# A change to a kernel

A Trainium2 kernel in Tile. Each change is traced through the code before it is run; then its result is given, and at the end why.

## The inputs

From the reference program:

~~~python
D_MODEL = 2048
BATCH = 1
SEQ = 256
DEPTH = 1
MIX_WIDTH = D_MODEL
POOL_WIDTH = MIX_WIDTH // 2
POOL_WINDOWS = (2, 4, 8, 16)
POOL_GROUP = POOL_WIDTH // len(POOL_WINDOWS)
ATTN_WIDTH = MIX_WIDTH - POOL_WIDTH
HEAD_DIM = 128
N_HEADS = ATTN_WIDTH // HEAD_DIM
DILATED_PATTERNS = ((128, 1), (512, 4), (2048, 16))
MAX_WINDOW = max(w for w, _ in DILATED_PATTERNS)
Q_BLOCK = 128
IN_WIDTH = POOL_WIDTH + 3 * ATTN_WIDTH
D_FF = 4 * D_MODEL
NORM_EPS = 1e-6
N_MEM = 256
D_MIX = D_MODEL
D_DELTA = D_MIX // 2
D_CONV = D_MIX - D_DELTA
DN_HEADS = 8
DN_HEAD_DIM = D_DELTA // DN_HEADS
DN_CONV_W = 4
DN_CHUNK = 64
CF_CONV_W = 31
XA_HEADS = 4
XA_HEAD_DIM = D_MODEL // XA_HEADS
D_FF_2 = 4 * D_MODEL
EPS = 1e-6
D_IN = 4 * D_DELTA + 2 * DN_HEADS + 2 * D_CONV
_drawn_inputs = setup_inputs
def setup_inputs(seed=0):
    out = dict(first_inputs(seed))
    for name, value in second_inputs(seed + 1).items():
        if name != "x":
            out[name + "_2"] = value
    return out
def setup_inputs(seed=0):
    import zlib
    import numpy as np
    out = dict(_drawn_inputs(seed))
    spreads = {}
    factors = {'norm_mix_g_2': 3.596,
     'dn_norm_g_2': 8.0,
     'cf_dw_b_2': 3.221,
     'cf_ln_g_2': 20.3,
     'cf_ln_b_2': 23.556,
     'norm_xa_g_2': 8.0,
     'norm_mem_g_2': 8.0,
     'norm_mlp_g_2': 12.62,
     'norm_final_g_2': 22.649}
    for name, (base, spread) in spreads.items():
        noise = np.random.default_rng([zlib.crc32(name.encode()), seed]).standard_normal(out[name].shape)
        drawn = base * np.exp(spread * noise) if base else spread * noise
        out[name] = __import__('jax').numpy.asarray(drawn.astype(out[name].dtype))
    for name, factor in factors.items():
        out[name] = (out[name] * factor).astype(out[name].dtype)
    return out
~~~

## The kernel

This version passes the check below.

~~~python
import math
from contextlib import ExitStack
import numpy as np
import concourse.bacc as bacc
import concourse.bass as bass
import concourse.tile as tile
from concourse import mybir
from concourse.bass_utils import run_bass_kernel_spmd
F32 = mybir.dt.float32
F32R = mybir.dt.float32r
I32 = mybir.dt.int32
AF = mybir.ActivationFunctionType
ALU = mybir.AluOpType
AX = mybir.AxisListType
D = 2048
T = 256
KT = D // 128
EPS = 1e-6
HEADS = 8
WINDOWS = (2, 4, 8, 16)
PATTERNS = ((128, 1), (512, 4), (2048, 16))
SLOPES = [2.0 ** (-8.0 * (h + 1) / HEADS) for h in range(HEADS)]
NEG = -1.0e30
NT = 10
NB = 7
NRAW = 4
MEM_LAG = 11
RSQRT_SEED = 0x5F3759DF
VEC_COLS = [
    ("g_mix", 16), ("pool_scale", 8), ("g_pool", 8), ("g_attn", 8), ("g_mlp", 16),
    ("g_fin", 16), ("g_mix2", 16), ("g_dn", 1), ("cf_b", 8), ("ln_g", 8), ("ln_b", 8),
    ("g_xa", 16), ("g_mem", 16), ("g_mlp2", 16), ("g_fin2", 16),
    ("dn_w", 96), ("cf_w", 248), ("a_log", 8), ("dt_bias", 8),
]
VEC_OFF = {}
_o = 0
for _n, _w in VEC_COLS:
    VEC_OFF[_n] = (_o, _w)
    _o += _w
NVEC = _o
CON_COLS = [
    ("ident", 128), ("dist", 384), ("logc", 384), ("tri", 128), ("mid", 128),
    ("after", 128), ("causal", 128), ("winv", 16),
]
CON_OFF = {}
_o = 0
for _n, _w in CON_COLS:
    CON_OFF[_n] = (_o, _w)
    _o += _w
NCON = _o
def shape_constants():
    p = np.arange(128)
    c = np.zeros((128, NCON), np.float32)
    def put(name, v):
        o, w = CON_OFF[name]
        c[:, o:o + w] = v
    put("ident", np.eye(128))
    d0 = p[:, None] - p[None, :]
    d1 = 128 + p[:, None] - np.arange(256)[None, :]
    d = np.concatenate([d0, d1], axis=1)
    cnt = sum(((d >= 0) & (d <= w) & (d % s == 0)).astype(int) for w, s in PATTERNS)
    put("dist", np.where(cnt > 0, d, 0))
    put("logc", np.where(cnt > 0, np.log(np.maximum(cnt, 1)), NEG))
    s, t = p[:, None], p[None, :]
    put("tri", s <= t)
    put("mid", ((s >= 64) & (s <= t)).astype(int) - ((s < 64) & (s > t)).astype(int))
    put("after", s > t)
    put("causal", np.where(s <= t, 0.0, NEG))
    put("winv", np.broadcast_to(1.0 / (np.arange(16) + 1.0), (128, 16)))
    return c
def build(ctx, tc, a):
    nc = tc.nc
    PSUM = bass.MemoryType.PSUM
    cp = ctx.enter_context(tc.tile_pool(name="cp", bufs=1))
    wp = ctx.enter_context(tc.tile_pool(name="wp", bufs=3))
    p2 = ctx.enter_context(tc.tile_pool(name="p2", bufs=57))
    tp = ctx.enter_context(tc.tile_pool(name="tp", bufs=3))
    mm = ctx.enter_context(tc.tile_pool(name="mm", bufs=4, space=PSUM))
    sm = ctx.enter_context(tc.tile_pool(name="sm", bufs=4, space=PSUM))
    dp = ctx.enter_context(tc.tile_pool(name="dp", bufs=1, space=bass.MemoryType.DRAM))
    vec = cp.tile([128, NVEC], F32, name="vec")
    con = cp.tile([128, NCON], F32, name="con")
    ones = cp.tile([128, 1], F32, name="ones")
    avg = cp.tile([128, 128], F32, name="avg")
    def V(name, i=None, n=1):
        o, w = VEC_OFF[name]
        if i is None:
            return vec[:, o:o + w]
        return vec[:, o + i:o + i + n]
    def C(name):
        o, w = CON_OFF[name]
        return con[:, o:o + w]
    ident = C("ident")
    def big(dt=F32, name="b"):
        return p2.tile([128, 512], dt, name=name, tag="p2")
    class Packed:
        def __init__(self, n, name):
            self.t = [big(F32, name) for _ in range((n + 1) // 2)]
        def __getitem__(self, i):
            return self.t[i // 2][:, (i % 2) * 256:(i % 2) * 256 + 256]
    def tmp(name="t", w=256, dt=F32):
        return tp.tile([128, w], dt, name=name, tag="t", bufs=NT)
    def bg(name, w=256):
        return tp.tile([128, w], F32, name=name, tag="bg", bufs=NB)
    def long(name):
        return tp.tile([128, 256], F32, name=name, tag="long", bufs=8)
    def tiny(w, tag="y", bufs=8):
        return tp.tile([128, w], F32, name=tag, tag=f"{tag}{w}", bufs=bufs)
    def psum(name="ps"):
        return sm.tile([128, 512], F32, name=name, tag="sm")
    def mul(out, x, y, eng=None):
        (eng or nc.vector).tensor_mul(out, x, y)
    def add(out, x, y, eng=None):
        (eng or nc.vector).tensor_add(out, x, y)
    def stt(out, x, s, y, op0, op1):
        nc.vector.scalar_tensor_tensor(out=out, in0=x, scalar=s, in1=y, op0=op0, op1=op1)
    share = {"every": 0, "n": 0}
    def wload(src, parts=1, hook=None):
        raw = wp.tile([128, 1024], F32, name="raw", tag="raw", bufs=NRAW)
        hi = wp.tile([128, 1024], F32R, name="wH", tag="wH", bufs=3)
        lo = wp.tile([128, 1024], F32R, name="wL", tag="wL", bufs=3)
        n = 1024 // parts
        for i in range(parts):
            c = slice(i * n, i * n + n)
            nc.sync.dma_start(out=raw[:, c], in_=src[:, c])
            if hook:
                hook()
            nc.scalar.copy(hi[:, c], raw[:, c])
            share["n"] += 1
            eng = nc.gpsimd if share["every"] and share["n"] % share["every"] == 0 else nc.vector
            eng.tensor_sub(lo[:, c], raw[:, c], hi[:, c].bitcast(F32))
        return hi, lo
    def split(src, scale=None, name="a"):
        t = big(F32R, name)
        if scale is None:
            nc.scalar.copy(t[:, :256], src)
            nc.vector.tensor_sub(t[:, 256:], src, t[:, :256].bitcast(F32))
        else:
            nc.scalar.activation(t[:, :256], src, AF.Copy, scale=scale)
            stt(t[:, 256:], src, scale, t[:, :256].bitcast(F32), ALU.mult, ALU.subtract)
        return t
    def halves(ps, p=128):
        c = tmp("c")
        nc.scalar.copy(c[:p], ps[:p, 256:])
        s = tmp("s")
        add(s[:p], ps[:p, :256], c[:p])
        return s
    class Queue:
        def __init__(self, width):
            self.width, self.todo, self.active = width, [], []
        def put(self, task):
            self.todo.append(task)
        def step(self):
            while self.todo and len(self.active) < self.width:
                if self.todo[0] is None:
                    if self.active:
                        break
                    self.todo.pop(0)
                    continue
                self.active.append(self.todo.pop(0))
            for g in list(self.active):
                if next(g, STOP) is STOP:
                    self.active.remove(g)
        def drain(self):
            while self.todo or self.active:
                self.step()
    STOP = object()
    queues = []
    def pump():
        for q in queues:
            q.step()
    def gemm_f(W, groups, at, evac, first=None, hook=None):
        nkg = len(at) // 8
        for group in groups:
            ps = {f: mm.tile([128, 512], F32, name="mm", tag="mm") for f in group}
            for kg in range(nkg):
                for f in group:
                    hi, lo = wload(W(f, kg), 4 if hook and f == group[0] and kg == 0 else 1, hook)
                    for k in range(8):
                        x = at[kg * 8 + k]
                        start = kg == 0 and k == 0
                        last = kg == nkg - 1 and k == 7
                        w = slice(k * 128, k * 128 + 128)
                        nc.tensor.matmul(ps[f], lhsT=hi[:, w], rhs=x, start=start, stop=False)
                        nc.tensor.matmul(ps[f][:, :256], lhsT=lo[:, w], rhs=x[:, :256],
                                         start=False, stop=last)
            if first:
                first()
            first = hook = None
            for f in group:
                evac(f, ps[f])
                pump()
    def gemm_t(W, ns, at, evac):
        for n in ns:
            ps = [mm.tile([128, 512], F32, name="mt", tag="mm") for _ in range(2)]
            for kg in range(8):
                hi, lo = wload(W(n, kg))
                for k in range(2):
                    x = at[kg * 2 + k]
                    first = kg == 0 and k == 0
                    last = kg == 7 and k == 1
                    w = slice(k * 512, k * 512 + 512)
                    for t in range(2):
                        xh = x[:, t * 128:t * 128 + 128]
                        xl = x[:, 256 + t * 128:256 + t * 128 + 128]
                        nc.tensor.matmul(ps[t], lhsT=xh, rhs=hi[:, w], start=first, stop=False)
                        nc.tensor.matmul(ps[t], lhsT=xh, rhs=lo[:, w], start=False, stop=False)
                        nc.tensor.matmul(ps[t], lhsT=xl, rhs=hi[:, w], start=False, stop=last)
                if kg % 2 == 1 and kg < 7:
                    pump()
            for t in range(2):
                evac(n, t, ps[t])
            pump()
    def rsqrt(v, w):
        r = tiny(w, "r")
        ri = r.bitcast(I32)
        nc.vector.tensor_scalar(out=ri, in0=v.bitcast(I32), scalar1=1, scalar2=None,
                                op0=ALU.logical_shift_right)
        nc.vector.tensor_scalar(out=ri, in0=ri, scalar1=-1, scalar2=RSQRT_SEED,
                                op0=ALU.mult, op1=ALU.add)
        h = tiny(w, "h")
        nc.vector.tensor_scalar(out=h, in0=v, scalar1=-0.5, scalar2=None, op0=ALU.mult)
        t = tiny(w, "t")
        for _ in range(3):
            mul(t, r, r)
            mul(t, t, h)
            stt(r, t, 1.5, r, ALU.add, ALU.mult)
        return r
    class Stat:
        def __init__(self):
            self.acc = long("acc")
            self.n = 0
        def add_sq(self, src, scale=1.0, eng=None):
            if self.n == 0:
                nc.scalar.activation(self.acc, src, AF.Square, scale=scale)
            else:
                q = bg("sq")
                nc.scalar.activation(q, src, AF.Square, scale=scale)
                add(self.acc, self.acc, q, eng or nc.gpsimd)
            self.n += 1
        def mean(self, n, eps=EPS):
            ps = psum()
            for t in range(2):
                nc.tensor.matmul(ps[:, t:t + 1], lhsT=self.acc[:, t * 128:t * 128 + 128], rhs=ones,
                                 start=True, stop=True)
            v = tiny(2, "v")
            nc.vector.tensor_scalar(out=v, in0=ps[:, :2], scalar1=1.0 / n, scalar2=eps,
                                    op0=ALU.mult, op1=ALU.add)
            return v
        def rstd(self, n):
            return rsqrt(self.mean(n), 2)
    def bcast(r):
        ps = psum()
        for t in range(2):
            nc.tensor.matmul(ps[:, t * 128:t * 128 + 128], lhsT=r[:, t:t + 1].to_broadcast([128, 128]),
                             rhs=ident, start=True, stop=True)
        b = long("rb")
        nc.scalar.copy(b, ps[:, :256])
        return b
    X = Packed(KT, "X")
    nc.sync.dma_start(out=vec[:, :16], in_=a["vec"][:, :16])
    nc.vector.memset(ones, 1.0)
    nc.vector.memset(avg, 1.0 / 1024.0)
    def load_x(i):
        nc.sync.dma_start(out=X.t[i], in_=a["xT"][:, i])
        for k in (2 * i, 2 * i + 1):
            at[k] = split(X[k], V("g_mix", k))
    def start_loads(n):
        if n == 0:
            load_x(1)
        elif n == 1:
            load_x(2)
        elif n == 2:
            load_x(3)
        elif n == 4:
            for i in range(4, 8):
                load_x(i)
        elif n == 6:
            nc.sync.dma_start(out=con, in_=a["con"])
            nc.sync.dma_start(out=vec[:, 16:], in_=a["vec"][:, 16:])
            load_pool()
    at = [None] * KT
    load_x(0)
    st = Stat()
    norm = {}
    def first_stats():
        for k in range(KT):
            st.add_sq(X[k], eng=nc.vector)
        norm["r"] = st.rstd(D)
        norm["b"] = bcast(norm["r"])
    pw = [big(F32, "pw") for _ in range(4)]
    def load_pool():
        for g in range(4):
            nc.sync.dma_start(out=pw[g], in_=a["pool_w"][:, g, :])
    stp = Stat()
    yp = Packed(8, "yp")
    dcur = []
    def evac_u(f, ps):
        s = halves(ps)
        u = big(F32, "u")
        nc.gpsimd.memset(u[:, :16], 0.0)
        mul(u[:, 16:272], s, norm["b"])
        cur = u
        g = f // 2
        for j in range(g + 1):
            sh = 1 << j
            nxt = big(F32, "us")
            lo = 2 * sh - 1
            add(nxt[:, lo:272], cur[:, lo:272], cur[:, lo - sh:272 - sh], nc.gpsimd)
            cur = nxt
        w = WINDOWS[g]
        d = tmp("d")
        stt(d, cur[:, 16:272], 1.0 / w, u[:, 16:272], ALU.mult, ALU.subtract)
        e = tiny(16, "e", 3)
        mul(e[:, :w], cur[:, 16:16 + w], C("winv")[:, :w])
        nc.vector.tensor_sub(d[:, :w], e[:, :w], u[:, 16:16 + w])
        dcur.append(d)
        if f % 2 == 1:
            for o in range(2):
                po = psum()
                for c in range(2):
                    nc.tensor.matmul(po[:, :256], lhsT=pw[g][:, c * 256 + o * 128:c * 256 + o * 128 + 128],
                                     rhs=dcur[c], start=c == 0, stop=c == 1)
                i = g * 2 + o
                nc.scalar.activation(yp[i], po[:, :256], AF.Copy, scale=V("pool_scale", i))
                stp.add_sq(yp[i])
            dcur.clear()
    count = iter(range(99))
    gemm_f(lambda f, kg: a["w_in_f"][f, kg], [[0, 1, 2, 3]] + [[f] for f in range(4, 8)], at, evac_u,
           first_stats, lambda: start_loads(next(count)))
    ymix = [None] * 16
    def norm_out(raw, gname, st, base):
        rb = bcast(st.rstd(1024))
        yield
        for i in range(8):
            y = bg("yn")
            stt(y, raw[i], V(gname, i), rb, ALU.mult, ALU.mult)
            ymix[base + i] = split(y)
            if i % 2:
                yield
    qk, pts = {}, {}
    ya = Packed(8, "ya")
    sta = Stat()
    attn_q = Queue(2)
    queues.append(attn_q)
    attn_q.put(norm_out(yp, "g_pool", stp, 0))
    def attention(h):
        q, k = qk[h][:, :256], qk[h][:, 256:]
        t = big(F32, "at")[:, :384]
        stt(t, C("dist"), -SLOPES[h], C("logc"), ALU.mult, ALU.add)
        ps = psum()
        nc.tensor.matmul(ps[:, :128], lhsT=q[:, :128], rhs=k[:, :128], start=True, stop=True)
        nc.tensor.matmul(ps[:, 128:384], lhsT=q[:, 128:], rhs=k, start=True, stop=True)
        stt(t, ps[:, :384], 128.0 ** -0.5, t, ALU.mult, ALU.add)
        m = tiny(2, "m")
        nc.vector.reduce_max(m[:, 0:1], t[:, :128], axis=AX.X)
        nc.vector.reduce_max(m[:, 1:2], t[:, 128:], axis=AX.X)
        nm = tiny(2, "nm")
        nc.vector.tensor_scalar(out=nm, in0=m, scalar1=-1.0, scalar2=None, op0=ALU.mult)
        l = tiny(2, "l")
        nc.scalar.activation(t[:, :128], t[:, :128], AF.Exp, bias=nm[:, 0:1], accum_out=l[:, 0:1])
        nc.scalar.activation(t[:, 128:], t[:, 128:], AF.Exp, bias=nm[:, 1:2], accum_out=l[:, 1:2])
        nc.vector.reciprocal(l, l)
        nc.scalar.activation(t[:, :128], t[:, :128], AF.Copy, scale=l[:, 0:1])
        nc.scalar.activation(t[:, 128:], t[:, 128:], AF.Copy, scale=l[:, 1:2])
        yield
        pt = psum()
        for j in range(3):
            nc.tensor.transpose(pt[:, j * 128:j * 128 + 128], t[:, j * 128:j * 128 + 128], ident)
        pts[h] = big(F32, "apt")
        nc.vector.tensor_copy(pts[h][:, :384], pt[:, :384])
    def attn_out(h, v):
        c = slice((h % 4) * 128, (h % 4) * 128 + 128)
        po = psum()
        nc.tensor.matmul(po[:, :256], lhsT=v[0][:, c], rhs=pts[h][:, :256], start=True, stop=False)
        nc.tensor.matmul(po[:, 128:256], lhsT=v[1][:, c], rhs=pts[h][:, 256:384], start=False, stop=True)
        nc.scalar.copy(ya[h], po[:, :256])
        sta.add_sq(ya[h])
    def evac_qk(f, ps):
        h, is_k = f % 8, f >= 16
        s = halves(ps)
        if not is_k:
            qk[h] = big(F32, "qk")
        o = 256 if is_k else 0
        mul(qk[h][:, o:o + 256], s, norm["b"])
        if is_k:
            attn_q.put(attention(h))
    order = [[f] for h in range(8) for f in (8 + h, 16 + h)]
    gemm_f(lambda f, kg: a["w_in_f"][f, kg], order, at, evac_qk)
    vt = [None, None]
    def evac_v(n, t, ps):
        vt[t] = big(F32, "v")
        nc.scalar.activation(vt[t], ps, AF.Copy, scale=norm["r"][:, t:t + 1])
        if t == 1:
            if n == 1:
                attn_q.drain()
            for h in range(4 * n, 4 * n + 4):
                attn_out(h, vt)
    gemm_t(lambda n, kg: a["w_in_t"][n, kg], range(2), at, evac_v)
    attn_q.put(norm_out(ya, "g_attn", sta, 8))
    attn_q.drain()
    SPLIT4 = [[0, 1, 2, 3]] + [[f] for f in range(4, 16)]
    ALLF = [[f] for f in range(16)]
    def residual(gain, rb=None, after=None):
        st = Stat()
        nxt = [None] * KT
        def evac(f, ps):
            s = halves(ps)
            if rb is not None:
                mul(s, s, rb)
            add(X[f], X[f], s)
            if gain is not None:
                nxt[f] = split(X[f], gain(f))
            st.add_sq(X[f])
            if after is not None:
                after(f)
        return evac, nxt, st
    ev, at, st = residual(lambda f: V("g_mlp", f))
    gemm_f(lambda f, kg: a["w_out_f"][f, kg], SPLIT4, ymix, ev)
    def mlp(w1, w2, at, st, gain, after=None, before=None):
        r = st.rstd(D)
        rr = tiny(2, "rr")
        mul(rr, r, r)
        rb = bcast(rr)
        for half in range(2):
            hid = []
            def evac_up(f, ps):
                s = halves(ps)
                q = tmp("t")
                stt(q, s, 0.0, s, ALU.max, ALU.mult)
                hid.append(split(q, name="h"))
            def evac_add(f, ps):
                s = halves(ps)
                mul(s, s, rb)
                add(X[f], X[f], s)
            gemm_f(lambda f, kg: a[w1][half * 32 + f, kg], [[f] for f in range(32)], at, evac_up)
            if half == 0:
                ev = evac_add
            else:
                ev, nxt, st2 = residual(gain, rb, after)
            if half == 1 and before:
                before()
            gemm_f(lambda f, kg: a[w2][f, half * 4 + kg], ALLF, hid, ev)
        return nxt, st2
    gg = cp.tile([128, 16], F32, name="gg")
    mul(gg, V("g_fin"), V("g_mix2"))
    stg = Stat()
    xs = dp.tile([8, 128, 512], F32, name="xs")
    def after_first(f):
        stg.add_sq(X[f], V("g_fin", f))
        if f % 2:
            nc.sync.dma_start(out=xs[f // 2], in_=X.t[f // 2])
    ba_w = {}
    def load_ba():
        w = long("wba")
        nc.sync.dma_start(out=w, in_=a["w_ba"])
        wb = ba_w["w"] = big(F32R, "wb").rearrange("p (k c) -> p k c", k=KT)
        w3 = w.rearrange("p (k c) -> p k c", k=KT)
        nc.scalar.copy(wb[:, :, 0:16], w3)
        nc.vector.tensor_sub(wb[:, :, 16:32], w3, wb[:, :, 0:16].bitcast(F32))
    at, st = mlp("w_up_f", "w_down_f", at, st, lambda f: gg[:, f:f + 1], after_first, load_ba)
    wb = ba_w["w"]
    r1 = st.rstd(D)
    m2 = stg.mean(D, 0.0)
    v2 = tiny(2, "v2")
    mul(v2, r1, r1)
    mul(v2, v2, m2)
    nc.vector.tensor_scalar(out=v2, in0=v2, scalar1=EPS, scalar2=None, op0=ALU.add)
    r2 = rsqrt(v2, 2)
    mul(r2, r2, r1)
    r1b = bcast(r1)
    cb = bcast(r2)
    half_w = cp.tile([128, 345], F32, name="half_w")
    o = VEC_OFF["dn_w"][0]
    nc.vector.tensor_scalar(out=half_w[:, :344], in0=vec[:, o:o + 344], scalar1=0.5, scalar2=None,
                            op0=ALU.mult)
    nc.vector.tensor_scalar(out=half_w[:, 344:345], in0=V("g_dn"), scalar1=0.5, scalar2=None,
                            op0=ALU.mult)
    hln = cp.tile([128, 16], F32, name="hln")
    o = VEC_OFF["ln_g"][0]
    nc.vector.tensor_scalar(out=hln, in0=vec[:, o:o + 16], scalar1=0.5, scalar2=None, op0=ALU.mult)
    def keep(name, w=16):
        return cp.tile([128, w], F32, name=name)
    def v28(x):
        return x.rearrange("p (t h) -> p t h", t=2)
    def ts(out, x, s1, s2, o0, o1=None):
        if o1 is None:
            nc.vector.tensor_scalar(out=out, in0=x, scalar1=s1, scalar2=None, op0=o0)
        else:
            nc.vector.tensor_scalar(out=out, in0=x, scalar1=s1, scalar2=s2, op0=o0, op1=o1)
    baT = long("baT")
    def project_ba():
        ps = mm.tile([128, 512], F32, name="mba", tag="mm")
        for k in range(KT):
            nc.tensor.matmul(ps[:16], lhsT=wb[:, k, 0:16], rhs=at[k], start=k == 0, stop=False)
            nc.tensor.matmul(ps[:16, :256], lhsT=wb[:, k, 16:32], rhs=at[k][:, :256], start=False,
                             stop=k == KT - 1)
        s = halves(ps, 16)
        mul(baT[:16], s[:16], cb[:16])
    beta, gmid, eg = keep("beta"), keep("gmid"), keep("eg", 32)
    Dt = [big(F32, "Dt") for _ in range(4)]
    def gates():
        ps = psum()
        for t in range(2):
            nc.tensor.transpose(ps[:, t * 16:t * 16 + 16], baT[:16, t * 128:t * 128 + 128], ident[:16, :16])
        ba = keep("ba", 32)
        nc.vector.tensor_copy(ba, ps[:, :32])
        b3 = ba.rearrange("p (t c) -> p t c", t=2)
        nc.scalar.activation(v28(beta), b3[:, :, 0:8], AF.Tanh, scale=0.5)
        ts(beta, beta, 0.5, 0.5, ALU.mult, ALU.add)
        y, e, z, z2, pl, gl = (keep(n) for n in ("y", "e", "z", "z2", "pl", "gl"))
        for t in range(2):
            add(y[:, t * 8:t * 8 + 8], b3[:, t, 8:16], V("dt_bias"))
        nc.scalar.activation(e, y, AF.Abs)
        nc.scalar.activation(e, e, AF.Exp, scale=-1.0)
        ts(z, e, 2.0, None, ALU.add)
        nc.vector.reciprocal(z, z)
        mul(z, z, e)
        mul(z2, z, z)
        ts(pl, z2, 1.0 / 17.0, 1.0 / 15.0, ALU.mult, ALU.add)
        for n in (13, 11, 9, 7, 5, 3, 1):
            mul(pl, pl, z2)
            ts(pl, pl, 1.0 / n, None, ALU.add)
        mul(pl, pl, z)
        ts(y, y, 0.0, None, ALU.max)
        stt(y, pl, 2.0, y, ALU.mult, ALU.add)
        ea = keep("ea", 8)
        nc.scalar.activation(ea, V("a_log"), AF.Exp)
        for t in range(2):
            stt(gl[:, t * 8:t * 8 + 8], y[:, t * 8:t * 8 + 8], -1.0, ea, ALU.mult, ALU.mult)
        yield
        ps = psum()
        nc.tensor.matmul(ps[:, 0:16], lhsT=C("mid"), rhs=gl, start=True, stop=True)
        nc.tensor.matmul(ps[:, 16:32], lhsT=C("tri"), rhs=gl, start=True, stop=True)
        nc.tensor.matmul(ps[:, 32:48], lhsT=C("after"), rhs=gl, start=True, stop=True)
        nc.vector.tensor_copy(gmid, ps[:, 0:16])
        nc.scalar.activation(eg, ps[:, 16:48], AF.Exp)
        for b in (0, 2, 1, 3):
            if b < 2:
                yield
            ps = psum()
            for j in range(4):
                u = b * 4 + j
                nc.tensor.matmul(ps[:, j * 128:j * 128 + 128],
                                 lhsT=gmid[:, u:u + 1].to_broadcast([128, 128]), rhs=ident,
                                 start=True, stop=True)
            for j in range(4):
                u = b * 4 + j
                c = slice(j * 128, j * 128 + 128)
                stt(Dt[b][:, c], ps[:, c], gmid[:, u:u + 1], C("causal"), ALU.subtract, ALU.add)
            nc.scalar.activation(Dt[b], Dt[b], AF.Exp)
    delta_q = Queue(3)
    queues.append(delta_q)
    X = Packed(KT, "X2")
    def reload_x():
        for f in range(16):
            if f % 2 == 0:
                nc.sync.dma_start(out=X.t[f // 2], in_=xs[f // 2])
            g = bg("xg")
            nc.scalar.activation(g, X[f], AF.Copy, scale=V("g_fin", f))
            mul(X[f], g, r1b, nc.gpsimd)
            if f % 4 == 3:
                yield
    kq, vT = {}, {}
    MT = [big(F32, "MT") for _ in range(4)]
    AT = [big(F32, "AT") for _ in range(4)]
    kd = [big(F32, "kd") for _ in range(2)]
    vtk = [big(F32, "vtk") for _ in range(4)]
    hs = [keep(f"hs{h}") for h in range(8)]
    def U(tiles, u):
        return tiles[u // 4][:, (u % 4) * 128:(u % 4) * 128 + 128]
    def unit(h, t):
        return t * 8 + h
    def prep(h):
        pv = psum()
        for t in range(2):
            nc.tensor.transpose(pv[:, t * 128:t * 128 + 128], vT[h][:, t * 128:t * 128 + 128], ident)
        ps = psum()
        for j in range(4):
            nc.tensor.transpose(ps[:, j * 128:j * 128 + 128], kq[h][:, j * 128:j * 128 + 128], ident)
        ss = tiny(4, "ss")
        for j in range(4):
            q = bg("sqt", 128)
            nc.scalar.activation(q, ps[:, j * 128:j * 128 + 128], AF.Square, accum_out=ss[:, j:j + 1])
        ts(ss, ss, EPS, None, ALU.add)
        r = rsqrt(ss, 4)
        H = hs[h]
        nc.vector.tensor_copy(H[:, 0:4], r)
        mul(H[:, 4:6], v28(beta)[:, :, h], r[:, 0:2])
        mul(H[:, 6:8], H[:, 4:6], r[:, 0:2])
        mul(H[:, 8:10], ss[:, 0:2], r[:, 0:2])
        mul(H[:, 10:11], r[:, 0:1], eg[:, 16 + h:17 + h])
        ts(H[:, 11:12], eg[:, 8 + h:9 + h], -1.0, None, ALU.mult)
        ts(H[:, 12:14], r[:, 2:4], 128.0 ** -0.5, None, ALU.mult)
        nc.scalar.activation(U(kd, h), ps[:, 0:128], AF.Copy, scale=H[:, 10:11])
        for t in range(2):
            nc.scalar.activation(U(vtk, unit(h, t)), pv[:, t * 128:t * 128 + 128], AF.Copy,
                                 scale=H[:, 8 + t:9 + t])
        yield
        sc = psum()
        view = kq[h].rearrange("p (j c) -> p j c", j=2)
        for t in range(2):
            nc.tensor.matmul(sc[:, t * 256:t * 256 + 256], lhsT=kq[h][:, t * 128:t * 128 + 128],
                             rhs=view[:, :, t * 128:t * 128 + 128], start=True, stop=True)
        for t in range(2):
            u = unit(h, t)
            stt(U(MT, u), sc[:, t * 256:t * 256 + 128], H[:, 6 + t:7 + t], U(Dt, u), ALU.mult, ALU.mult)
            stt(U(AT, u), sc[:, t * 256 + 128:t * 256 + 256], H[:, t:t + 1], U(Dt, u), ALU.mult, ALU.mult)
    def evac_qkv(f, ps):
        kind, h = f // 8, f % 8
        s = halves(ps)
        x = tmp("xc")
        mul(x, s, cb, nc.gpsimd)
        yv = tmp("yc")
        nc.scalar.activation(yv, x, AF.Copy, scale=half_w[:, f * 4 + 3:f * 4 + 4])
        for j in range(1, 4):
            stt(yv[:, j:], x[:, :256 - j], half_w[:, f * 4 + 3 - j:f * 4 + 4 - j], yv[:, j:],
                ALU.mult, ALU.add)
        th = tmp("th")
        nc.scalar.activation(th, yv, AF.Tanh)
        if kind == 0:
            kq[h] = big(F32, "kq")
            out = kq[h][:, 256:]
        elif kind == 1:
            out = kq[h][:, :256]
        else:
            out = vT[h] = tp.tile([128, 256], F32, name="vT", tag="vT", bufs=3)
        stt(out, th, 1.0, yv, ALU.add, ALU.mult)
        if kind == 2:
            delta_q.put(prep(h))
    order = [[j * 8 + h] for h in range(8) for j in range(3)]
    w_qkvz = lambda f, kg: a["w_qkvz_f"][f, kg]
    gemm_f(w_qkvz, order[:1], at, evac_qkv, project_ba)
    delta_q.put(gates())
    gemm_f(w_qkvz, order[1:], at, evac_qkv)
    XA = [big(F32, "XA") for _ in range(2)]
    XB = [big(F32, "XB") for _ in range(4)]
    ymix = [None] * 16
    zs = Packed(8, "zs")
    def invert():
        for x in XA + XB:
            nc.gpsimd.memset(x, 0.0)
        db = dp.tile([4, 16, 32, 32], F32, name="db")
        for i in range(4):
            for b in range(4):
                nc.sync.dma_start(
                    out=db[i, b * 4:b * 4 + 4].rearrange("u s c -> s u c"),
                    in_=MT[b].rearrange("p (u c) -> p u c", u=4)[32 * i:32 * i + 32, :, 32 * i:32 * i + 32])
        tb = tp.tile([64, 1024], F32, name="tb", tag="inv", bufs=2)
        nc.sync.dma_start(out=tb, in_=db.rearrange("i u s c -> (i u) (s c)"))
        xb = tp.tile([64, 1024], F32, name="xb", tag="inv", bufs=2)
        nc.gpsimd.memset(xb, 0.0)
        nc.gpsimd.memset(xb[:, 0:1024:33], 1.0)
        t3 = tb.rearrange("p (s c) -> p s c", s=32)
        x3 = xb.rearrange("p (c s) -> p c s", c=32)
        yield
        for j in range(31):
            n = 31 - j
            w = bg("fs")[:64]
            w3 = w[:, :n * (j + 1)].rearrange("p (i s) -> p i s", i=n)
            mul(w3, t3[:, j, j + 1:32].unsqueeze(2).to_broadcast([64, n, j + 1]),
                x3[:, j, 0:j + 1].unsqueeze(1).to_broadcast([64, n, j + 1]))
            nc.vector.tensor_sub(x3[:, j + 1:32, 0:j + 1], x3[:, j + 1:32, 0:j + 1], w3)
            if j % 16 == 15:
                yield
        dx = dp.tile([4, 16, 32, 32], F32, name="dx")
        nc.sync.dma_start(out=dx.rearrange("i u c s -> (i u) (c s)"), in_=xb)
        xav = [x.rearrange("p (u s) -> p u s", u=8) for x in XA]
        xbv = [x.rearrange("p (u s) -> p u s", u=4) for x in XB]
        for i in range(4):
            o = (i % 2) * 32
            for b in range(2):
                nc.sync.dma_start(out=xav[b][32 * i:32 * i + 32, :, o:o + 32],
                                    in_=dx[i, b * 8:b * 8 + 8].rearrange("u c s -> c u s"))
        for i in range(4):
            o = (i % 2) * 32
            for b in range(4):
                nc.vector.transpose(xbv[b][32 * i:32 * i + 32, :, 32 * i:32 * i + 32],
                                    xav[b // 2][32 * i:32 * i + 32, (b % 2) * 4:(b % 2) * 4 + 4, o:o + 32])
        yield
        pairs = ((0, 32), (64, 96))
        mtv = [x.rearrange("p (u c) -> p u c", u=4) for x in MT]
        xa = [xav[b // 2][:, (b % 2) * 4:(b % 2) * 4 + 4, :] for b in range(4)]
        Ps = [None] * 4
        for b in range(4):
            p1 = psum()
            for l, g in pairs:
                for u in range(4):
                    nc.tensor.matmul(p1[g:g + 32, u * 32:u * 32 + 32], lhsT=mtv[b][l:l + 32, u, g:g + 32],
                                     rhs=xa[b][l:l + 32, u, 0:32], start=True, stop=True)
            Ps[b] = bg("ip")
            for l, g in pairs:
                nc.scalar.copy(Ps[b][g:g + 32, :128], p1[g:g + 32, :128])
        yield
        for b in range(4):
            pp, P, xt = psum(), Ps[b], xbv[b]
            for l, g in pairs:
                for u in range(4):
                    c = slice(u * 32, u * 32 + 32)
                    nc.tensor.matmul(pp[g:g + 32, c], lhsT=xt[g:g + 32, u, g:g + 32], rhs=P[g:g + 32, c],
                                     start=True, stop=True)
                    c2 = slice(128 + u * 32, 128 + u * 32 + 32)
                    nc.tensor.matmul(pp[l:l + 32, c2], lhsT=P[g:g + 32, c], rhs=xt[g:g + 32, u, g:g + 32],
                                     start=True, stop=True)
            pv = pp.rearrange("p (x u c) -> p x u c", x=4, u=4)
            for l, g in pairs:
                ts(xa[b][g:g + 32, :, 0:32], pv[g:g + 32, 0], -1.0, None, ALU.mult)
                ts(xt[l:l + 32, :, g:g + 32], pv[l:l + 32, 1], -1.0, None, ALU.mult)
        yield
        for b in range(4):
            p3 = psum()
            for u in range(4):
                nc.tensor.matmul(p3[64:128, u * 64:u * 64 + 64], lhsT=mtv[b][0:64, u, 64:128],
                                 rhs=xa[b][0:64, u, 0:64], start=True, stop=True)
            Ps[b] = bg("ip")
            nc.scalar.copy(Ps[b][64:128], p3[64:128, :256])
        yield
        for b in range(4):
            p4 = psum()
            for u in range(4):
                nc.tensor.matmul(p4[0:64, u * 64:u * 64 + 64], lhsT=Ps[b][64:128, u * 64:u * 64 + 64],
                                 rhs=xbv[b][64:128, u, 64:128], start=True, stop=True)
            ts(xbv[b][0:64, :, 64:128], p4[0:64, :256].rearrange("p (u c) -> p u c", u=4), -1.0, None,
               ALU.mult)
    def chain(h):
        u0, u1 = unit(h, 0), unit(h, 1)
        H = hs[h]
        ps = psum()
        nc.tensor.matmul(ps[:, :128], lhsT=U(XB, u0), rhs=U(vtk, u0), start=True, stop=True)
        W = big(F32, "W")
        U0, S, ot = W[:, 0:128], W[:, 128:256], W[:, 256:512]
        R, U1 = U0, S
        nc.scalar.activation(U0, ps[:, :128], AF.Copy, scale=H[:, 4:5])
        yield
        s1 = psum()
        nc.tensor.matmul(s1[:, :128], lhsT=U(kd, h), rhs=U0, start=True, stop=True)
        nc.tensor.matmul(s1[:, 128:256], lhsT=U(AT, u0), rhs=U0, start=True, stop=True)
        nc.vector.tensor_copy(S, s1[:, :128])
        nc.scalar.copy(ot[:, :128], s1[:, 128:256])
        yield
        zq = psum()
        nc.tensor.matmul(zq[:, :128], lhsT=kq[h][:, 128:256], rhs=S, start=True, stop=True)
        nc.tensor.matmul(zq[:, 128:256], lhsT=kq[h][:, 384:512], rhs=S, start=True, stop=True)
        stt(R, zq[:, :128], H[:, 11:12], U(vtk, u1), ALU.mult, ALU.add)
        nc.scalar.activation(ot[:, 128:], zq[:, 128:256], AF.Copy, scale=eg[:, u1:u1 + 1])
        yield
        ps = psum()
        nc.tensor.matmul(ps[:, :128], lhsT=U(XB, u1), rhs=R, start=True, stop=True)
        nc.scalar.activation(U1, ps[:, :128], AF.Copy, scale=H[:, 5:6])
        yield
        o = psum()
        nc.tensor.matmul(o[:, :128], lhsT=U(AT, u1), rhs=U1, start=True, stop=True)
        add(ot[:, 128:], o[:, :128], ot[:, 128:])
        so = tiny(2, "so")
        for t in range(2):
            q = bg("sqt", 128)
            nc.scalar.activation(q, ot[:, t * 128:t * 128 + 128], AF.Square, accum_out=so[:, t:t + 1])
        rq = H[:, 12:14]
        mul(so, so, rq)
        mul(so, so, rq)
        ts(so, so, 1.0 / 128.0, EPS, ALU.mult, ALU.add)
        F = rsqrt(so, 2)
        mul(F, F, rq)
        for t in range(2):
            ts(ot[:, t * 128:t * 128 + 128], ot[:, t * 128:t * 128 + 128], F[:, t:t + 1], None, ALU.mult)
        yield
        pt = psum()
        for t in range(2):
            nc.tensor.transpose(pt[:, t * 128:t * 128 + 128], ot[:, t * 128:t * 128 + 128], ident)
        yo = bg("yo")
        stt(yo, pt[:, :256], half_w[:, 344:345], zs[h], ALU.mult, ALU.mult)
        ymix[h] = split(yo)
    def evac_z(f, ps):
        s = halves(ps)
        x = tmp("xc")
        mul(x, s, cb, nc.gpsimd)
        th = tmp("th")
        nc.scalar.activation(th, x, AF.Tanh, scale=0.5)
        stt(zs[f - 24], th, 1.0, x, ALU.add, ALU.mult)
    delta_q.drain()
    delta_q.width = 1
    delta_q.put(invert())
    gemm_f(lambda f, kg: a["w_qkvz_f"][f, kg], [[f] for f in range(24, 32)], at, evac_z)
    gemm_at = at
    cy, cin = Packed(8, "cy"), Packed(8, "cin")
    lsum = long("lsum")
    stl = Stat()
    conv_q = Queue(1)
    queues.append(conv_q)
    def conv(i):
        x, y = cin[i], cy[i]
        w = lambda j: half_w[:, 96 + i * 31 + 30 - j:96 + i * 31 + 30 - j + 1]
        nc.scalar.activation(y, x, AF.Identity, scale=w(0), bias=V("cf_b", i))
        z = tp.tile([128, 256], F32, name="cz", tag="cz", bufs=2)
        nc.gpsimd.memset(z[:, :1], 0.0)
        nc.scalar.activation(z[:, 1:], x[:, :255], AF.Copy, scale=w(1))
        k = 2
        for step in range(5):
            for n in range(6 if step < 4 else 5):
                if n % 2 == 0 and n < 5 and k < 30:
                    p = bg("cp")
                    nc.scalar.activation(p[:, k:], x[:, :256 - k], AF.Copy, scale=w(k))
                    add(z[:, k:], z[:, k:], p[:, k:], nc.gpsimd)
                else:
                    stt(y[:, k:], x[:, :256 - k], w(k), y[:, k:], ALU.mult, ALU.add)
                k += 1
            yield
        assert k == 31
        add(y, y, z)
        if i == 0:
            nc.gpsimd.tensor_copy(lsum, y)
        else:
            add(lsum, lsum, y, nc.gpsimd)
    def layer_norm():
        ps = psum()
        nc.tensor.matmul(ps[:, :256], lhsT=avg, rhs=lsum, start=True, stop=True)
        mu = long("mu")
        nc.scalar.copy(mu, ps[:, :256])
        for i in range(8):
            nc.gpsimd.tensor_sub(cy[i], cy[i], mu)
            stl.add_sq(cy[i])
            if i % 2:
                yield
        yield
        lb = bcast(stl.rstd(1024))
        for i in range(8):
            yv = bg("yc")
            mul(yv, cy[i], lb, nc.gpsimd)
            w = bg("xc")
            nc.scalar.activation(w, yv, AF.Identity, scale=hln[:, i:i + 1], bias=hln[:, 8 + i:9 + i])
            th = bg("th")
            nc.scalar.activation(th, w, AF.Tanh)
            q = bg("t")
            stt(q, th, 1.0, w, ALU.add, ALU.mult)
            ymix[8 + i] = split(q)
            if i % 2:
                yield
    def evac_glu(f, ps):
        i = f % 8
        s = halves(ps)
        if f < 8:
            mul(cin[i], s, cb)
            return
        x = tmp("xc")
        mul(x, s, cb, nc.gpsimd)
        th = tmp("th")
        nc.scalar.activation(th, x, AF.Tanh, scale=0.5)
        stt(cin[i], th, 1.0, cin[i], ALU.add, ALU.mult)
        conv_q.put(conv(i))
    mt = [None] * 16
    stm = Stat()
    def mem_prep():
        for _ in range(MEM_LAG):
            yield
        for c in range(8):
            raw = big(F32, "mraw")
            nc.sync.dma_start(out=raw, in_=a["memT"][:, c * 512:c * 512 + 512])
            for j in range(2):
                src = raw[:, j * 256:j * 256 + 256]
                mt[c * 2 + j] = split(src, V("g_mem", c * 2 + j))
                stm.add_sq(src)
            if c % 2:
                yield
    delta_q.drain()
    delta_q.width = 4
    for h in range(8):
        delta_q.put(chain(h))
    xq = Queue(1)
    queues.append(xq)
    xq.put(mem_prep())
    share["every"] = 4
    gemm_f(lambda f, kg: a["w_glu_f"][f, kg], [[f] for i in range(8) for f in (i, 8 + i)], at, evac_glu)
    delta_q.drain()
    xq.drain()
    xq.put(reload_x())
    conv_q.put(None)
    conv_q.put(layer_norm())
    conv_q.width = 2
    rm = stm.rstd(D)
    rmb = bcast(rm)
    vm = [[None] * 4 for _ in range(2)]
    def evac_vm(n, t, ps):
        vm[t][n] = big(F32, "vm")
        nc.scalar.activation(vm[t][n], ps, AF.Copy, scale=rm[:, t:t + 1])
    gemm_t(lambda n, kg: a["xa_wv_t"][n, kg], range(4), mt, evac_vm)
    km = Packed(16, "km")
    def evac_km(f, ps):
        s = halves(ps)
        mul(km[f], s, rmb)
    gemm_f(lambda f, kg: a["xa_wk_f"][f, kg], ALLF, mt, evac_km)
    conv_q.drain()
    xq.drain()
    share["every"] = 0
    ev, at, st = residual(lambda f: V("g_xa", f))
    gemm_f(lambda f, kg: a["w_out2_f"][f, kg], SPLIT4, ymix, ev)
    rx = st.rstd(D)
    sx = tiny(2, "sx")
    ts(sx, rx, 512.0 ** -0.5, None, ALU.mult)
    nsx = tiny(2, "nsx")
    ts(nsx, sx, -1.0, None, ALU.mult)
    qx = {}
    xa_q = Queue(2)
    queues.append(xa_q)
    xo = [None] * 16
    def xattn(h):
        p = big(F32, "xp")
        for t in range(2):
            ps = psum()
            for j in range(4):
                nc.tensor.matmul(ps[:, :256], lhsT=qx[4 * h + j][:, t * 128:t * 128 + 128], rhs=km[4 * h + j],
                                 start=j == 0, stop=j == 3)
            m = tiny(1, "xm")
            nc.vector.reduce_max(m, ps[:, :256], axis=AX.X)
            mul(m, m, nsx[:, t:t + 1])
            l = tiny(1, "xl")
            pt_ = p[:, t * 256:t * 256 + 256]
            nc.scalar.activation(pt_, ps[:, :256], AF.Exp, scale=sx[:, t:t + 1], bias=m, accum_out=l)
            nc.vector.reciprocal(l, l)
            ts(pt_, pt_, l, None, ALU.mult)
            yield
        pp = psum()
        for t in range(2):
            for m_ in range(2):
                nc.tensor.transpose(pp[:, m_ * 256 + t * 128:m_ * 256 + t * 128 + 128],
                                    p[:, t * 256 + m_ * 128:t * 256 + m_ * 128 + 128], ident)
        pT = big(F32, "xpT")
        nc.vector.tensor_copy(pT, pp)
        yield
        for j in range(4):
            po = psum()
            for m_ in range(2):
                nc.tensor.matmul(po[:, :256], lhsT=vm[m_][h][:, j * 128:j * 128 + 128],
                                 rhs=pT[:, m_ * 256:m_ * 256 + 256], start=m_ == 0, stop=m_ == 1)
            xo[4 * h + j] = split(po[:, :256])
    def evac_q(f, ps):
        c = tmp("c")
        nc.scalar.copy(c, ps[:, 256:])
        if f % 2 == 0:
            qx[f] = big(F32, "qx")
            qx[f + 1] = qx[f][:, 256:]
            qx[f] = qx[f][:, :256]
        add(qx[f], ps[:, :256], c)
        if f % 4 == 3:
            xa_q.put(xattn(f // 4))
    gemm_f(lambda f, kg: a["xa_wq_f"][f, kg], ALLF, at, evac_q)
    xa_q.drain()
    ev, at, st = residual(lambda f: V("g_mlp2", f))
    gemm_f(lambda f, kg: a["xa_wo_f"][f, kg], SPLIT4, xo, ev)
    xg = [big(F32, "xg") for _ in range(8)]
    def after_last(f):
        nc.scalar.activation(xg[f // 2][:, (f % 2) * 256:(f % 2) * 256 + 256], X[f], AF.Copy,
                             scale=V("g_fin2", f))
    _, st = mlp("mlp1_f", "mlp2_f", at, st, None, after_last)
    rb = bcast(st.rstd(D))
    for i in range(8):
        o = xg[i].rearrange("p (f t) -> p f t", f=2)
        eng = nc.gpsimd if i in (2, 5) else nc.vector
        mul(o, o, rb.unsqueeze(1).to_broadcast([128, 2, 256]), eng)
        (nc.sync, nc.scalar)[i % 2].dma_start(out=a["out"][:, 2 * i:2 * i + 2, :], in_=o)
def tile_f(w):
    k, f = w.shape
    return np.ascontiguousarray(
        w.reshape(k // 1024, 8, 128, f // 128, 128).transpose(3, 0, 2, 1, 4)).reshape(
            f // 128, k // 1024, 128, 1024)
def tile_t(w):
    k, f = w.shape
    return np.ascontiguousarray(
        w.reshape(k // 256, 2, 128, f // 512, 512).transpose(3, 0, 2, 1, 4)).reshape(
            f // 512, k // 256, 128, 1024)
def feat(x):
    n = x.shape[1] // 128
    return np.ascontiguousarray(x.T.reshape(n, 128, x.shape[0]).transpose(1, 0, 2))
def arrange(i):
    i = {k: np.asarray(v) for k, v in i.items()}
    col = lambda v: np.ascontiguousarray(v.reshape(-1, 128).T)
    rep = lambda v: np.broadcast_to(v.reshape(1, -1), (128, v.size))
    taps = lambda w: w.reshape(w.shape[0], -1, 128).transpose(2, 1, 0).reshape(128, -1)
    parts = {
        "g_mix": col(i["norm_mix_g"]), "pool_scale": col(i["pool_scale"]),
        "g_pool": col(i["pool_out_norm_g"]), "g_attn": col(i["attn_out_norm_g"]),
        "g_mlp": col(i["norm_mlp_g"]), "g_fin": col(i["norm_final_g"]),
        "g_mix2": col(i["norm_mix_g_2"]), "g_dn": col(i["dn_norm_g_2"]),
        "cf_b": col(i["cf_dw_b_2"]), "ln_g": col(i["cf_ln_g_2"]), "ln_b": col(i["cf_ln_b_2"]),
        "g_xa": col(i["norm_xa_g_2"]), "g_mem": col(i["norm_mem_g_2"]),
        "g_mlp2": col(i["norm_mlp_g_2"]), "g_fin2": col(i["norm_final_g_2"]),
        "dn_w": taps(i["dn_conv_w_2"][0]), "cf_w": taps(i["cf_dw_w_2"][0]),
        "a_log": rep(i["dn_a_log_2"]), "dt_bias": rep(i["dn_dt_bias_2"]),
    }
    w_in, w_in2 = i["w_in"][0], i["w_in_2"][0]
    return {
        "xT": feat(i["x"][0]).reshape(128, 8, 512),
        "memT": feat(i["mem_2"][0]).reshape(128, KT * T),
        "vec": np.ascontiguousarray(np.concatenate([parts[n] for n, _ in VEC_COLS], axis=1)),
        "con": shape_constants(),
        "pool_w": np.ascontiguousarray(
            i["pool_w"][0].reshape(4, 2, 128, 256).transpose(2, 0, 1, 3)).reshape(128, 4, 512),
        "w_in_f": tile_f(w_in[:, :3072]), "w_in_t": tile_t(w_in[:, 3072:]),
        "w_out_f": tile_f(i["w_out"][0]),
        "w_up_f": tile_f(i["w_up"][0]), "w_down_f": tile_f(i["w_down"][0]),
        "w_qkvz_f": tile_f(w_in2[:, :4096]),
        "w_ba": np.ascontiguousarray(
            w_in2[:, 4096:4112].reshape(KT, 128, 16).transpose(1, 0, 2)).reshape(128, 256),
        "w_glu_f": tile_f(w_in2[:, 4112:]),
        "w_out2_f": tile_f(i["w_out_2"][0]),
        "xa_wq_f": tile_f(i["xa_wq_2"][0]), "xa_wk_f": tile_f(i["xa_wk_2"][0]),
        "xa_wv_t": tile_t(i["xa_wv_2"][0]), "xa_wo_f": tile_f(i["xa_wo_2"][0]),
        "mlp1_f": tile_f(i["mlp_w1_2"][0]), "mlp2_f": tile_f(i["mlp_w2_2"][0]),
    }
def kernel(**inputs):
    arrays = arrange(inputs)
    nc = bacc.Bacc("TRN2", target_bir_lowering=False, num_devices=1)
    aps = {n: nc.dram_tensor(n, v.shape, mybir.dt.from_np(v.dtype), kind="ExternalInput").ap()
           for n, v in arrays.items()}
    aps["out"] = nc.dram_tensor("out", (128, KT, T), F32, kind="ExternalOutput").ap()
    with tile.TileContext(nc, schedule_with_timeline_sim=True) as tc:
        with ExitStack() as ctx:
            build(ctx, tc, aps)
    r = run_bass_kernel_spmd(nc, [arrays], core_ids=[0])
    o = r.results[0]["out"]
    return np.ascontiguousarray(o.transpose(1, 0, 2).reshape(D, T).T).reshape(1, T, D)
~~~

## The check

Each version is built for the chip and then run in the instruction-level simulator with its race detector on. The run must end, and the outputs must be finite and agree with the reference within bounds. A version can fail by a data race, a semaphore race, a deadlock, NaN or inf, wrong values, a read of memory that it has not written, or a refusal by the build. The simulator fills memory that was never written with NaN and refuses most reads of bytes that still belong to an earlier tile. Tile gives a tile its slot at its first write; tiles of one tag take their slots in the order in which the code first writes them, while other ready work may be reordered; a deadlock over slots is found when the kernel is built. The race detector takes semaphore waits and drains, with what follows from them, as order. Queue order serves between TensorE's matmuls and transposes, except in the row-tile case below; on another engine it does not order a compute instruction's write after an earlier compute instruction's read, whatever the distance. It also counts as data races, when nothing orders them, two engines on one PSUM bank and 32-partition quadrant, reads included; two matmuls from different row tiles of one tiling mode into one bank and quadrant; and two Pool instructions in which different Q7 cores both read or both write the same 16 partitions, the cores being counted from each operand's start partition. A wait on an engine's compute instruction covers its earlier compute instructions. Most reads of SBUF or PSUM bytes last written under another tensor's name are refused, padding included.

## Change 1, to the kernel above

~~~diff
--- before.py
+++ after.py
@@ -158,7 +158,7 @@
                     self.todo.pop(0)
                     continue
                 self.active.append(self.todo.pop(0))
-            for g in list(self.active):
+            for g in reversed(list(self.active)):
                 if next(g, STOP) is STOP:
                     self.active.remove(g)
         def drain(self):
@@ -231,12 +231,13 @@
             self.acc = long("acc")
             self.n = 0
         def add_sq(self, src, scale=1.0, eng=None):
+            eng = eng or (nc.gpsimd if self.n % 2 else nc.vector)
             if self.n == 0:
                 nc.scalar.activation(self.acc, src, AF.Square, scale=scale)
             else:
                 q = bg("sq")
                 nc.scalar.activation(q, src, AF.Square, scale=scale)
-                add(self.acc, self.acc, q, eng or nc.gpsimd)
+                add(self.acc, self.acc, q, eng)
             self.n += 1
         def mean(self, n, eps=EPS):
             ps = psum()
@@ -343,7 +344,9 @@
     sta = Stat()
     attn_q = Queue(2)
     queues.append(attn_q)
-    attn_q.put(norm_out(yp, "g_pool", stp, 0))
+    pool_q = Queue(1)
+    queues.append(pool_q)
+    pool_q.put(norm_out(yp, "g_pool", stp, 0))
     def attention(h):
         q, k = qk[h][:, :256], qk[h][:, 256:]
         t = big(F32, "at")[:, :384]
~~~

### Trace

1. The hunks.
 - `Queue.step`: active generators are advanced newest first. This touches the emission order of every queue whose width exceeds 1: `attn_q`, `delta_q`, `xa_q`, and `conv_q` at width 2.
 - `Stat.add_sq`: with no `eng` passed, the accumulation into `self.acc` alternates between Pool and Vector by `self.n`. It touches tags `long` and `bg` with no shape change.
 - `pool_q`: `norm_out(yp, "g_pool", stp, 0)` moves from `attn_q` to its own queue, which no line drains. It touches `ymix[0..7]`.

2. `pool_q`: is `ymix[0..7]` complete before `w_out_f` uses it? `norm_out` yields once after `bcast` and then after i = 1, 3, 5, 7, so six `next` calls finish it. `gemm_f(..., order, at, evac_qk)` has 16 groups of one, and each calls `pump()`, which walks `queues`. The sixth pump ends it, and `ymix[0]` to `ymix[7]` are all set by the fifth. The later `attn_q.drain()` is not needed for it. Closed by `evac(f, ps[f])` followed by `pump()`.

3. `add_sq`: are the new engines legal? `acc` and `q` are SBUF fp32 tiles (`long`, `bg`), and neither is PSUM. At n = 0 ScalarE writes `acc`; n = 1 goes to Pool, n = 2 to Vector, n = 15 to Pool. Each add reads and rewrites `acc` over all 128 partitions through one tile, so Tile sees a RAW edge and adds the wait across engines. `first_stats` still passes `eng=nc.vector`. The sums and their order are the same. Closed by `add(self.acc, self.acc, q, eng)`.

4. `attn_q`, width 2. `attention(h)` is put after the K evacuation, and the pump that follows runs its first part. The next pump, after the following Q evacuation, runs the second part and removes it. Two heads therefore never overlap, and the reversal has nothing to reorder. `pts[0..3]` exist before `attn_out` at n = 0, and the first pump in `gemm_t` finishes h = 7, well before n = 1. Removing from `self.active` while walking a reversed copy is safe because `list(self.active)` is a copy.

5. `delta_q`, width 3, holds `gates()` and then `prep(h)`. Does any `prep` step depend on a `gates` step that falls in the same pump? `delta_q.put(gates())` comes after `order[:1]` (f = 0). The following groups are f = 8, 16, 1, 9, 17, and so on.
 - Pump after f = 8: active is [gates]. Step 1 writes `beta`, `gl` and the rest, and stops at the first `yield`.
 - f = 16 has kind 2, so `delta_q.put(prep(h))` is called with h = 0 before the pump. `step` fills active to [gates, prep(0)], and reversed order calls prep(0) first.

6. First part of prep(0), against what has been written. `vT[0]` and `kq[0]` are written by f = 16, 0 and 8. `beta` was written in gates step 1. Then comes `mul(H[:, 10:11], r[:, 0:1], eg[:, 16 + h:17 + h])`, which reads `eg` column 16, and `ts(H[:, 11:12], eg[:, 8 + h:9 + h], ...)`, which reads column 8. Who writes `eg`? Only `nc.scalar.activation(eg, ps[:, 16:48], AF.Exp)`, which stands after the first `yield` of `gates`, in step 2. Step 2 now runs after prep(0) in this same pump. `eg` is `keep("eg", 32)`, a fresh `cp` tile with no memset. So two instructions read `eg` before any instruction has written it. In the old order, gates step 2 came first in that pump.

7. Could Tile put the read after the write? Its dependencies follow the order in which instructions are traced, so a read traced first makes the later activation a WAR successor of it. No schedule places the write first. The finding of step 6 stands on every schedule.

8. The next pump (after f = 1) repeats the pattern. prep(0) part two reads `U(Dt, 0)` and `U(Dt, 8)`, which lie in `Dt[0]` and `Dt[2]`. Gates step 3, which writes those two, now follows it, so this is a second read of unwritten tiles. prep(1) enters after f = 17, the fifth pump. Gates reached its fourth step in the fourth pump, where b = 1 and 3 were written, so later heads are sound.

9. Remaining queues. `chain(h)` generators share tags but not data: `W`, `H`, `ymix[h]` and the `U(kd, h)` slices are per head. `xattn` heads are likewise independent. `conv_q.put(None)` holds `layer_norm` until the convolutions finish. No fault is seen there.

10. Weighing: the `eg` read is certain and met first, and the `Dt` reads follow. `eg` has no slot or bytes of its own at that read, so the forecast is a refused read of never-written memory. NaN spreading, or a stall over the slot that only a first write grants, are lesser forms of the same fault.

Verdict before the run: it reads memory that it has not written, or goes out of bounds (chance of passing: 2 in 100).

### Result

The version read memory that it had not written, or went out of bounds.

~~~text
RuntimeError: Attempt to read data for sbuf tensor eg_9912 (id: 1782) accessed memory that's uninitialized
~~~

## Trying a fix

Step 6 found this fault: `eg_9912` (id 1782) is the `eg` tile whose columns 16 and 8 `prep(0)` reads before `gates` writes them. The repair must trace each `gates` step ahead of `prep` in every pump, which also cures step 8's `Dt` reads.

~~~diff
--- before.py
+++ after.py
@@ -553,4 +553,6 @@
                 stt(Dt[b][:, c], ps[:, c], gmid[:, u:u + 1], C("causal"), ALU.subtract, ALU.add)
             nc.scalar.activation(Dt[b], Dt[b], AF.Exp)
+    gate_q = Queue(1)
+    queues.append(gate_q)
     delta_q = Queue(3)
     queues.append(delta_q)
@@ -635,5 +637,5 @@
     w_qkvz = lambda f, kg: a["w_qkvz_f"][f, kg]
     gemm_f(w_qkvz, order[:1], at, evac_qkv, project_ba)
-    delta_q.put(gates())
+    gate_q.put(gates())
     gemm_f(w_qkvz, order[1:], at, evac_qkv)
     XA = [big(F32, "XA") for _ in range(2)]
~~~

`pump` walks `gate_q` before `delta_q`, so `eg` is written before `prep(0)` part one, and `Dt[0]` and `Dt[2]` before part two. `gates` ends in its fourth pump, long before the 23 remaining groups run out, so no drain is missing. No tile is added. The remaining risk is a hidden slot stall from the reversed `chain` heads, four abreast in `delta_q`, or from the alternating adds; their data are independent or tracked, so a pass is likely. Chance of passing: 90 in 100.

The patched version passed the check.

The pass confirms that running `gates` from its own queue, walked ahead of `delta_q`, cures the fault; the patched version was not run on a chip. All hunks of the change stay. What is given up is cover: `delta_q.drain()` no longer finishes `gates`, which now relies on having four pumps. No run tested the reversal, the alternating adds or `pool_q` alone.

## Why change 1 failed

The read of `eg`, which nothing had written, is refused: that comes from the message, and the order comes from the code, since Tile keeps a read and a write of the same bytes in traced order. Before the change, oldest-first advancing protected these lines. A chip would be harmed: leftover bytes would scale `kd` and the state term through `H[:, 10:12]`, which the code settles (not run).

The trace in hindsight. Steps 5 and 6 decided it by walking the pumps after f = 8 and f = 16 and finding the only writer of `eg` behind a `yield`.

Step 10 is false in "`eg` has no slot or bytes of its own at that read": the build finished, and the message names a placed sbuf tensor whose bytes were uninitialized. That also settles the stall over a slot it offered as a lesser form.

The second fault, step 8's reads of `Dt[0]` and `Dt[2]` before `gates` step 3, recounts correctly. The failing run stopped earlier, so it was not shown by a run. The patched version lacks it, because `gates` again goes first in each pump.

To carry over. When a change reverses the order in which a shared queue advances its generators, check each pair active together, pump by pump, for a step of one task that writes what the other reads or writes in the same pump.
